# A change to a kernel

A Trainium2 kernel in Tile for eight cores. Each change is traced through the code before it is run; then its result is given, and at the end why.

## The inputs

From the reference program:

~~~python
D_MODEL = 1024
BATCH = 1
SEQ = 1024
DEPTH = 1
N_HEADS_DIFF = 8
HEAD_DIM_DIFF = 64
V_DIM_DIFF = 2 * HEAD_DIM_DIFF
Q_BLOCK = 128
N_HEADS_GLA = 4
KEY_DIM_GLA = D_MODEL // 2 // N_HEADS_GLA
VAL_DIM_GLA = D_MODEL // N_HEADS_GLA
GLA_RANK = 16
GLA_TAU = 16.0
GLA_CHUNK = 64
N_GROUPS = 4
EXPERTS_PER_GROUP = 8
N_EXPERTS = N_GROUPS * EXPERTS_PER_GROUP
TOP_K_IN_GROUP = 2
D_EXPERT = D_MODEL // 2
MOE_BLOCK = 128
LN_EPS = 1e-5
DEEPNORM_ALPHA = (2.0 * DEPTH) ** 0.25
DEEPNORM_BETA = (8.0 * DEPTH) ** -0.25
W_QA = N_HEADS_DIFF * 2 * HEAD_DIM_DIFF
W_KA = N_HEADS_DIFF * 2 * HEAD_DIM_DIFF
W_VA = N_HEADS_DIFF * V_DIM_DIFF
W_QB = N_HEADS_GLA * KEY_DIM_GLA
W_KB = N_HEADS_GLA * KEY_DIM_GLA
W_VB = N_HEADS_GLA * VAL_DIM_GLA
W_GB = N_HEADS_GLA * VAL_DIM_GLA
W_AB = GLA_RANK
W_GATES = 2 * D_MODEL
IN_WIDTHS = (W_QA, W_KA, W_VA, W_QB, W_KB, W_VB, W_GB, W_AB, W_GATES)
D_IN = W_QA + W_KA + W_VA + W_QB + W_KB + W_VB + W_GB + W_AB + W_GATES
~~~

The reference program's inputs, by name, type and shape, before any split over the cores:

~~~text
x: bfloat16 [1, 1024, 1024]
c: bfloat16 [1, 1024]
w_ada: bfloat16 [1, 1024, 6144]
b_ada: bfloat16 [1, 6144]
w_in: bfloat16 [1, 1024, 8208]
b_gates: bfloat16 [1, 2048]
w_alpha: bfloat16 [1, 16, 512]
b_alpha: bfloat16 [1, 512]
lambda_q1: bfloat16 [1, 64]
lambda_k1: bfloat16 [1, 64]
lambda_q2: bfloat16 [1, 64]
lambda_k2: bfloat16 [1, 64]
diff_norm_g: bfloat16 [1, 128]
gla_norm_g: bfloat16 [1, 256]
w_branch_a: bfloat16 [1, 1024, 1024]
w_branch_b: bfloat16 [1, 1024, 1024]
w_out: bfloat16 [1, 1024, 1024]
ln1_g: bfloat16 [1, 1024]
ln1_b: bfloat16 [1, 1024]
w_router_g: bfloat16 [1, 1024, 4]
b_router_g: bfloat16 [1, 4]
w_router_e: bfloat16 [1, 1024, 32]
b_router_e: bfloat16 [1, 32]
w_gate_e: bfloat16 [1, 32, 1024, 512]
w_up_e: bfloat16 [1, 32, 1024, 512]
w_down_e: bfloat16 [1, 32, 512, 1024]
ln2_g: bfloat16 [1, 1024]
ln2_b: bfloat16 [1, 1024]
~~~

## The kernel

This version passes the check below. Parts that the changes do not touch are left out, as marked.

~~~python
from contextlib import ExitStack
from concourse import bass, mybir
from concourse.libnrt import get_dma_mask_from_physical, logical_to_physical_core_id
from concourse.masks import make_identity
from concourse.kernels.custom_comms.mesh import (
    tile_mesh_allgather_device,
    tile_mesh_alltoall_device,
)
G8 = [list(range(8))]
W8 = ("core_a", "core_b", "hbm")
BF = mybir.dt.bfloat16
F16 = mybir.dt.float16
F32 = mybir.dt.float32
I32 = mybir.dt.int32
A = mybir.ActivationFunctionType
OP = mybir.AluOpType
# ... lines 17 to 19 left out
ALPHA = 2.0 ** 0.25
# ... lines 21 to 27 left out
def kernel(tc, ins, outs):
    nc = tc.nc
    V, S, P, T = nc.vector, nc.scalar, nc.gpsimd, nc.tensor
# ... lines 31 to 36 left out
    with es:
        dram = es.enter_context(tc.tile_pool(name="dram", bufs=1, space=bass.MemoryType.DRAM))
        cp = es.enter_context(tc.sbuf_pool(name="const", bufs=1))
        sp2 = es.enter_context(tc.sbuf_pool(name="small2", bufs=2))
        big = es.enter_context(tc.sbuf_pool(name="big", bufs=1))
        ps = es.enter_context(tc.psum_pool(name="ps", bufs=1))
        def B(off_kb, shape, dt, name):
            return big.tile(shape, dt, name=name, offset=int(off_kb * KB))
        def PS(bank, shape, dt, name):
            return ps.tile(shape, dt, name=name, offset=2 * KB * bank)
        mmc = [0]
        def mm(shape, dt=F32):
            mmc[0] ^= 1
            return PS(mmc[0], shape, dt, f"mm{mmc[0]}")
        x_sb = cp.tile([128, 1024], BF, name="x_sb")
        nc.sync.dma_start(out=x_sb[:], in_=ins["x"][0])
# ... lines 53 to 71 left out
        ident = cp.tile([128, 128], BF, name="ident")
        make_identity(nc, ident[:])
# ... lines 74 to 83 left out
        V.tensor_copy(out=cf[:], in_=ccol[:])
        ce = cp.tile([128, 1], F32, name="ce")
        S.activation(ce[:], cf[:], A.Tanh, scale=0.5)
        V.tensor_scalar(out=ce[:], in0=ce[:], scalar1=0.5, scalar2=0.5, op0=OP.mult, op1=OP.add)
        cond = cp.tile([128, 1], BF, name="cond")
        V.tensor_tensor(out=cond[:], in0=cf[:], in1=ce[:], op=OP.mult)
        def ln_stats(src, tag):
            st = sp2.tile([128, 2, 6], F32, name="lnst")
            for hh in range(2):
                V.bn_stats(out=st[:, hh, :], in_=src[:, 512 * hh:512 * hh + 512])
            mv = sp2.tile([128, 2], F32, name="lnmv")
            V.bn_aggr(out=mv[:], in_=st[:].rearrange("p a b -> p (a b)"))
            rs = sp2.tile([128, 1], F32, name="lnrs")
            P.tensor_scalar(out=rs[:], in0=mv[:, 1:2], scalar1=EPS, scalar2=None, op0=OP.add)
            done = P.tensor_tensor(out=rs[:], in0=rs[:], in1=neghalf[:, 0:1], op=OP.pow)
            return mv, rs, done
        mv, rs, ln1_done = ln_stats(x_sb, "ln1")
        xh = B(126.5, [128, 1024], BF, "xh")
        V.tensor_scalar(out=xh[:], in0=x_sb[:], scalar1=mv[:, 0:1], scalar2=rs[:], op0=OP.subtract, op1=OP.mult)
        ps_t = [PS(6, [128, 512], BF, "tp"), PS(1, [128, 512], BF, "mm1")]
        for k in range(8):
            T.transpose(ps_t[k // 4][:, 128 * (k % 4):128 * (k % 4) + 128], xh[:, 128 * k:128 * k + 128], ident[:])
        xhT = B(128.5, [128, 1024], BF, "xhT")
        xh_done = V.tensor_copy(out=xhT[:, 0:512], in_=ps_t[0][:])
        S.copy(xhT[:, 512:1024], ps_t[1][:])
        ps_a = PS(7, [128, 48], F32, "po")
# ... lines 110 to 113 left out
        ps_b = PS(0, [128, 48], BF, "mm0")
        T.transpose(ps_b[:], bada[:], ident[0:48, 0:48])
        V.tensor_copy(out=badT[:], in_=ps_b[:])
        ps_w = PS(0, [128, 512], F32, "mm0")
        for j in range(15):
            T.matmul(ps_w[:], lhsT=ident[:], rhs=x_sb[:, 0:512], start=True, stop=True)
        V.tensor_copy(out=adap[:, 0:16], in_=ps_a[:, 0:16])
# ... lines 121 to 141 left out
        for at, off in ((0, 2048), (128, 4096), (272, 5120)):
# ... lines 143 to 207 left out
        with tc.manual_schedule(engines={ET.Activation, ET.DVE}):
# ... lines 209 to 211 left out
            for k in range(8):
                uk = u[:, :, k, :]
                if k in (2, 6):
                    S.activation(uk, uk, A.Identity, scale=sc1p[:, k:k + 1], bias=adaT[:, k:k + 1])
# ... lines 216 to 271 left out
        live = {}
# ... lines 273 to 284 left out
        def half(hh):
            return slice(512 * hh, 512 * hh + 512)
        def mmt(bank, key, shape, dt=F32):
            live[key] = PS(bank, shape, dt, f"mm{bank}")
            return live[key]
        def chunk(w, key, hh, sl):
            p_ = mmt(sl["mm"][0], (key, hh), [128, 512])
            for k in range(8):
                T.matmul(p_[:], lhsT=w[:, k, :], rhs=u[:, 4 * hh:4 * hh + 4, k, :], start=(k == 0), stop=(k == 7))
        def qk(hh, ks):
            if ks[0] == 0:
                live["q", hh] = PS(2 + hh, [128, 512], F32, f"ckq{hh}")
                live["k", hh] = PS(4 + hh, [128, 512], F32, f"ckk{hh}")
# ... lines 298 to 303 left out
        def _(sl):
            live["ada"] = PS(7, [128, 48], F32, "po")
# ... lines 306 to 317 left out
        def _(sl):
            live["arow0"] = B(152, [128, 1024], F32, "arow0")
            spread_mm(0, sl["mm"])
# ... lines 321 to 324 left out
        def _(hh, sl):
            p_ = live.pop(("q", hh))
            for c in range(2):
                S.activation(qA[c][0:64, half(hh)], p_[64 * c:64 * c + 64, :], A.Copy, scale=0.125)
        @family("evk")
        def _(hh, sl):
            p_ = live.pop(("k", hh))
            for c in range(2):
                if hh == 1:
                    V.tensor_copy(out=kA[c][0:64, half(hh)], in_=p_[64 * c:64 * c + 64, :])
                else:
                    S.copy(kA[c][0:64, half(hh)], p_[64 * c:64 * c + 64, :])
        @family("tok")
        def _(b, sl):
            p_ = mmt(sl["mm"][0], ("tok", b), [128, 512])
# ... lines 340 to 342 left out
        def _(b, sl):
            p_ = live["tok", b]
            S.copy(Vv[:, b, :], p_[:, 0:272])
            t = sp2.tile([128, 128], F32, name="tg")
            S.activation(t[:], p_[:, 272:400], A.Tanh, scale=0.5)
# ... lines 348 to 361 left out
        def _(sl):
            S.activation(lsum[:], lsum[:], A.Exp)
        @task("sv3")
        def _(sl):
            V.tensor_tensor(out=nlam[:], in0=lsum[:, 1:2], in1=lsum[:, 0:1], op=OP.subtract)
# ... lines 367 to 371 left out
        def _(ic, sl):
            i, c = divmod(ic, 10)
            L = 128 * (i + 1)
            if c == 0:
                live["su", i] = sp2.tile([128, 2], F32, name="su")
            p_ = PS(2 + 2 * c, [128, 512 if i < 4 else 1024], F32, f"S{c}")
            nh = (L + 511) // 512
            for hh in range(nh):
                e = min(L, 512 * hh + 512)
                last = hh == nh - 1
                T.matmul(p_[:, 512 * hh:e], lhsT=qA[c][:, 128 * i:128 * i + 128], rhs=kA[c][:, 512 * hh:e], start=True, stop=not last)
                if last:
                    T.matmul(p_[:, L - 128:L], lhsT=ident[:], rhs=cmask[:], start=False, stop=True)
            live["S", ic] = p_
        @family("M")
        def _(ic, sl):
            L = 128 * (ic // 10 + 1)
            nm = sp2.tile([128, 1], F32, name=f"nm{ic % 10}")
            V.tensor_reduce(out=nm[:], in_=live["S", ic][:, 0:L], axis=AX.X, op=OP.max, negate=True)
            live["nm", ic] = nm
        @family("E")
        def _(ic, sl):
# ... lines 394 to 399 left out
            S.activation(pt[:, 0:L], live.pop(("S", ic))[:, 0:L], A.Exp, bias=live.pop(("nm", ic))[:], accum_out=live["su", i][:, c:c + 1])
            live["P", ic] = pt
        @family("BL")
        def _(i, sl):
            L = 128 * (i + 1)
            su = live["su", i]
            r = sp2.tile([128, 2], F32, name="r")
            V.reciprocal(out=r[:], in_=su[:])
            cn = sp2.tile([128, 1], F32, name="cn")
# ... lines 409 to 414 left out
        def _(i, sl):
            lim = sp2.tile([128, 2], F32, name="lim")
            P.tensor_tensor(out=lim[:], in0=big2[:], in1=live.pop(("su", i))[:, 0:1].to_broadcast([128, 2]), op=OP.mult)
            r2 = sp2.tile([128, 1], F32, name="r2")
# ... lines 419 to 421 left out
        def _(i, sl):
            pt_ = PS(6, [128, 1024], BF, "tp")
            at = live.pop(("at", i))
            for j in range(i + 1):
                T.transpose(pt_[:, 128 * j:128 * j + 128], at[:, 128 * j:128 * j + 128], ident[:])
            live["tp", i] = pt_
        @family("C")
        def _(i, sl):
# ... lines 430 to 432 left out
            S.copy(aT[:, 0:L], live.pop(("tp", i))[:, 0:L])
            live["aT", i] = aT
        @family("PV")
        def _(i, sl):
            po = PS(7, [128, 128], F32, "po")
# ... lines 438 to 442 left out
        def _(i, sl):
            lim = live.pop(("lim", i))
            oc = sp2.tile([128, 128], F32, name="oc")
# ... lines 446 to 448 left out
        def _(i, sl):
            jk = sp2.tile([128, 128], F32, name="jk")
            sq = sp2.tile([128, 4], F32, name="sq")
            S.activation(jk[:], live["oc", i][:], A.Square, scale=live["r2", i][:], accum_out=sq[:, 0:1])
# ... lines 453 to 465 left out
        def _(sl):
            p_ = mmt(sl["mm"][0], "dt", [16, 1024], BF)
            for b in range(8):
                T.transpose(p_[:, 128 * b:128 * b + 128], Vv[:, b, 256:272], ident[:])
        @task("da")
        def _(sl):
            live["abT"] = B(174.75, [16, 1024], BF, "abT")
            S.copy(live["abT"][:], live.pop("dt")[:])
        @family("dl")
        def _(hh, sl):
            q_ = mmt(sl["mm"][0], ("dl", hh), [128, 512])
            T.matmul(q_[:], lhsT=walp[:], rhs=live["abT"][:, half(hh)], start=True, stop=True)
        @family("db")
        def _(hh, sl):
            S.activation(az[:, half(hh)], live["dl", hh][:], A.Abs, bias=balf[:])
        @family("dz")
        def _(hh, sl):
            S.activation(z[:, half(hh)], live.pop(("dl", hh))[:], A.Identity, bias=balf[:])
        @task("dlog")
        def _(sl):
            S.activation(az[:], az[:], A.Exp, scale=-1.0)
            S.activation(az[:], az[:], A.Ln, bias=1.0)
        @task("ds1")
        def _(sl):
            V.scalar_tensor_tensor(out=z[:], in0=z[:], scalar=0.0, in1=az[:], op0=OP.min, op1=OP.subtract)
# ... lines 491 to 494 left out
        def _(sl):
            V.tensor_tensor(out=D[:], in0=Gc[:], in1=Gc[:, :, 31:32].to_broadcast([128, 16, 64]), op=OP.subtract)
# ... lines 497 to 500 left out
        def _(sl):
            S.activation(az[:], D[:].rearrange("p c t -> p (c t)"), A.Exp, scale=-1.0 / 16)
        @task("de2")
        def _(sl):
            S.activation(Ac[:], Gc[:, :, 63], A.Exp, scale=1.0 / 16)
            S.activation(Bc[:], D[:, :, 63], A.Exp, scale=1.0 / 16)
            S.activation(Cc[:], Gc[:, :, 31], A.Exp, scale=1.0 / 16)
        @task("de3")
        def _(sl):
            S.activation(z[:], D[:].rearrange("p c t -> p (c t)"), A.Exp, scale=1.0 / 16)
        for j, (nm_, w_) in enumerate((("ga", w_ga), ("gb", w_gb))):
            fams[nm_] = lambda hh, sl, w_=w_, nm_=nm_: chunk(w_, nm_, hh, sl)
            fams[nm_ + "e"] = lambda hh, sl, j=j, nm_=nm_: S.activation(gT[:, 4 * hh:4 * hh + 4, j, :], live.pop((nm_, hh))[:].rearrange("p (b t) -> p b t", t=128), A.Tanh, scale=0.5, bias=bgn[:, j:j + 1])
# ... lines 514 to 516 left out
        def _(hh, sl):
            V.tensor_tensor(out=kd[:, half(hh)], in0=live.pop(("kb", hh))[:], in1=az[:, half(hh)], op=OP.mult)
        @family("qbe")
        def _(hh, sl):
            V.scalar_tensor_tensor(out=qd[:, half(hh)], in0=live.pop(("qb", hh))[:], scalar=128.0 ** -0.5, in1=z[:, half(hh)], op0=OP.mult, op1=OP.mult)
        @family("gf")
        def _(q, sl):
            p_ = mmt(sl["mm"][0], ("gf", q), [128, 512], BF)
            for jj in range(4):
                b = 4 * q + jj
                T.transpose(p_[:, 128 * jj:128 * jj + 128], kd[:, 128 * b:128 * b + 128], ident[:])
        @family("gc")
        def _(q, sl):
# ... lines 530 to 534 left out
            S.copy(live["kt"][:, half(q)], live.pop(("gf", q))[:])
        @family("gk")
        def _(q, sl):
            kt = live["kt"]
            for hh in range(2):
                p_ = mmt(sl["mm"][hh], ("gk", q, hh), [128, 4, 128])
# ... lines 541 to 551 left out
        @family("st")
# ... lines 553 to 564 left out
        def _(q, sl):
            p_ = mmt(sl["mm"][0], ("gi", q), [128, 4, 128])
# ... lines 567 to 575 left out
        def _(q, sl):
            cs = live["cs"]
            p_ = mmt(sl["mm"][0], ("go", q), [128, 2, 128])
# ... lines 579 to 586 left out
        def _(q, sl):
            for jj in range(2):
                jk = sp2.tile([128, 128], F32, name="jk")
                S.activation(jk[:], live["go", q][:, jj, :], A.Square, accum_out=sssq[:, 2 * q + jj:2 * q + jj + 1])
# ... lines 591 to 594 left out
        def _(sl):
            sv_ = sssq[:].rearrange("p (b o) -> p b o", o=1)
            V.tensor_copy(out=SNDb[:, :, 128:129], in_=sv_)
            return V.tensor_tensor(out=SNDb[:, :, 129:130], in0=sv_, in1=SNDb[:, :, 128:129], op=OP.subtract)
# ... lines 599 to 610 left out
"""
        spp = {}
        def spread_mm(q, banks):
            spp[q] = []
            for half_, bank in enumerate(banks):
                p_ = PS(bank, [128, 512], F32, f"mm{bank}")
                for jj in range(4):
                    k = 8 * q + 4 * half_ + jj
                    T.matmul(p_[:, 128 * jj:128 * jj + 128], lhsT=ahi[:, k:k + 1].to_broadcast([128, 128]), rhs=ident[:], start=True, stop=False)
                    T.matmul(p_[:, 128 * jj:128 * jj + 128], lhsT=alo[:, k:k + 1].to_broadcast([128, 128]), rhs=ident[:], start=False, stop=True)
                spp[q].append(p_)
        def spread_out(q, row):
            for half_, p_ in enumerate(spp.pop(q)):
                S.copy(row[:, half(half_)], p_[:])
        def ada_take():
            V.tensor_reduce(out=adaT[:, 16:48], in_=adaR2[:].rearrange("p r j -> p j r"), axis=AX.X, op=OP.add)
            V.tensor_tensor(out=adaT[:, 16:48], in0=adaT[:, 16:48], in1=badT[:, 16:48], op=OP.add)
            V.tensor_scalar(out=adaT[:, 16:24], in0=adaT[:, 16:24], scalar1=0.5, scalar2=None, op0=OP.mult)
            V.tensor_scalar(out=adaT[:, 32:40], in0=adaT[:, 32:40], scalar1=1.0, scalar2=None, op0=OP.add)
            V.tensor_copy(out=ahi[:], in_=adaT[:, 16:48])
            V.tensor_tensor(out=alo[:], in0=adaT[:, 16:48], in1=ahi[:], op=OP.subtract)
        res_slots = {"m": "mm", "P": "P", "a": "at", "A": "aT"}
        with tc.collective(replica_groups=G8, shared_outs=[gts[:], adaR2[:], RCV[:], RCVb[:]], sems=4) as cc:
            sg_, s2, s0, s1 = cc.sems
            @task("gts")
            def _(sl):
                cc.remote_dma_broadcast_einops(gts[:], gT[:].rearrange("p b j t -> p b (j t)"), remote_sem=sg_, rearrange="R P S F -> S P R F")
                cc.remote_dma_broadcast_einops(adaR2[:], adap[:, 16:48], remote_sem=s2, repeat="R p f -> S p R f")
            with tc.manual_schedule(engines={ET.PE, ET.Activation, ET.DVE}):
                @task("adw")
                def _(sl):
                    cc.wait_inc(s2, 16, acquire=[adaR2[:]])
                    cc.wait_inc(sg_, 16, acquire=[gts[:]])
                for entry in ORDER.split():
                    nm, _, slots = entry.partition(":")
                    sl = {}
                    for ch in slots.split("."):
                        if ch:
                            sl[res_slots[ch[0]]] = [int(x) for x in ch[1:]]
                    if nm in tasks:
                        got = tasks[nm](sl)
                    else:
                        fam = nm.rstrip("0123456789")
                        got = fams[fam](int(nm[len(fam):]), sl)
                    if nm == "gs" or fam == "FN":
                        last_dve = got
            cc.remote_dma_broadcast_einops(RCV[:], SND[:], remote_sem=s0, rearrange="R P S F -> S P R F")
            cc.remote_dma_broadcast_einops(RCVb[:], SNDb[:], remote_sem=s1, rearrange="R P S F -> S P R F")
            for t in (wu, wd):
                for g in range(4):
                    tc.keep_in_program_order(P.memset(t[0:1, g, 0, 0:1], 0.0))
            cc.wait_inc(s0, 16, acquire=[RCV[:]])
            cc.wait_inc(s1, 16, acquire=[RCVb[:]])
        rows = {}
        for j, nm in enumerate(["ln1_g", "ln1_b", "ln2_g", "ln2_b"]):
            t = B(144 + 2 * j, [128, 1024], BF, "row_" + nm)
            nc.sync.dma_start(out=t[:], in_=ins[nm][0].partition_broadcast(128))
            rows[nm] = t
        load_expert(wu, "w_up_e", 8)
        load_expert(wd, "w_down_e", 4)
        arow = [live["arow0"]] + [B(152 + 4 * q, [128, 1024], F32, f"arow{q}") for q in range(1, 4)]
        g1row, sh2row, sc2row, g2row = arow
        def spread(q, banks):
            spread_mm(q, banks)
            spread_out(q, arow[q])
        ssq8 = cp.tile([128, 8], F32, name="ssq8")
        rs4 = cp.tile([128, 4], F32, name="rs4")
        diag = B(182, [128, 4, 128], BF, "diag")
        oaT = B(174, [128, 8, 128], BF, "oaT")
        obT = B(176, [128, 8, 128], BF, "obT")
        mixT = B(172, [128, 8, 128], BF, "mixT")
        ta = [B(168 + 2 * q, [128, 4, 128], F32, f"ta{q}") for q in range(2)]
        tb = [B(178 + 2 * q, [128, 4, 128], F32, f"tb{q}") for q in range(2)]
        pab = {}
        cut = 768
        lo_, hi_ = slice(0, cut), slice(cut, 1024)
        def branch(q, j, w, src):
            p_ = PS(2 + 2 * q + j, [128, 4, 128], F32, f"br{q}{j}")
            for jj in range(4):
                n = 4 * q + jj
                for k in range(8):
                    T.matmul(p_[:, jj, :], lhsT=w[:, k, 128 * n:128 * n + 128], rhs=src[:, k, :], start=(k == 0), stop=(k == 7))
            pab[q, j] = p_
        def stats(src, done):
            st = sp2.tile([128, 2, 6], F32, name="lnst")
# ... lines 696 to 701 stand in the diff
            P.tensor_scalar(out=rs[:, 0:1], in0=mv[:, 1:2], scalar1=EPS, scalar2=None, op0=OP.add)
            P.tensor_tensor(out=rs[:, 0:1], in0=rs[:, 0:1], in1=neghalf[:, 0:1], op=OP.pow)
            P.tensor_scalar(out=rs[:, 1:2], in0=mv[:, 0:1], scalar1=rs[:, 0:1], scalar2=-1.0, op0=OP.mult, op1=OP.mult)
            return mv, rs
        def norm_affine(out, src, mv, rs, grow, brow, tmp, split=True):
            if not split:
                for c_ in (half(0), half(1)):
                    V.scalar_tensor_tensor(out=tmp[:, c_], in0=src[:, c_], scalar=mv[:, 0:1], in1=grow[:, c_], op0=OP.subtract, op1=OP.mult)
                    V.scalar_tensor_tensor(out=out[:, c_], in0=tmp[:, c_], scalar=rs[:, 0:1], in1=brow[:, c_], op0=OP.mult, op1=OP.add)
                return
            S.activation(tmp[:, hi_], src[:, hi_], A.Identity, scale=rs[:, 0:1], bias=rs[:, 1:2])
            P.tensor_tensor(out=tmp[:, hi_], in0=tmp[:, hi_], in1=grow[:, hi_], op=OP.mult)
            P.tensor_tensor(out=out[:, hi_], in0=tmp[:, hi_], in1=brow[:, hi_], op=OP.add)
            for c_ in (half(0), slice(512, cut)):
                V.scalar_tensor_tensor(out=tmp[:, c_], in0=src[:, c_], scalar=mv[:, 0:1], in1=grow[:, c_], op0=OP.subtract, op1=OP.mult)
                V.scalar_tensor_tensor(out=out[:, c_], in0=tmp[:, c_], scalar=rs[:, 0:1], in1=brow[:, c_], op0=OP.mult, op1=OP.add)
        with tc.manual_schedule(engines={ET.PE, ET.Activation, ET.DVE}):
            for hf in range(2):
                p_ = PS(6 + hf, [128, 512], BF, f"oat{hf}")
                for jj in range(4):
                    T.transpose(p_[:, 128 * jj:128 * jj + 128], RCV[:, 4 * hf + jj, 0:128], ident[:])
                o_ = oaT[:, 4 * hf:4 * hf + 4, :].rearrange("p k t -> p (k t)")
                if hf == 0:
                    S.copy(o_, p_[:])
                else:
                    V.tensor_copy(out=o_, in_=p_[:])
            branch(0, 0, wba, oaT)
            branch(1, 0, wba, oaT)
            V.tensor_tensor(out=ssq8[:], in0=RCVb[:, :, 128], in1=RCVb[:, :, 129], op=OP.add)
            V.tensor_reduce(out=rs4[:], in_=ssq8[:].rearrange("p (h two) -> p h two", two=2), axis=AX.X, op=OP.add)
            P.tensor_scalar(out=rs4[:], in0=rs4[:], scalar1=1.0 / 256, scalar2=EPS, op0=OP.mult, op1=OP.add)
            rs4_done = P.tensor_tensor(out=rs4[:], in0=rs4[:], in1=neghalf[:], op=OP.pow)
            for h in range(4):
                V.tensor_scalar(out=diag[:, h, :], in0=ident[:], scalar1=rs4[:, h:h + 1], scalar2=None, op0=OP.mult)
            for hf in range(2):
                p_ = PS(6 + hf, [128, 512], F32, f"obt{hf}")
                for jj in range(4):
                    k = 4 * hf + jj
                    T.matmul(p_[:, 128 * jj:128 * jj + 128], lhsT=RCVb[:, k, 0:128], rhs=diag[:, k // 2, :], start=True, stop=True)
                o_ = obT[:, 4 * hf:4 * hf + 4, :].rearrange("p k t -> p (k t)")
                if hf == 0:
                    S.copy(o_, p_[:])
                else:
                    V.tensor_copy(out=o_, in_=p_[:])
            for q in range(2):
                V.scalar_tensor_tensor(out=ta[q][:], in0=gts[:, 4 * q:4 * q + 4, 0:128], scalar=1.0, in1=pab[q, 0][:], op0=OP.add, op1=OP.mult)
            spread(1, (0, 1))
            branch(0, 1, wbb, obT)
            branch(1, 1, wbb, obT)
            for q in range(2):
                V.scalar_tensor_tensor(out=tb[q][:], in0=gts[:, 4 * q:4 * q + 4, 128:256], scalar=1.0, in1=pab[q, 1][:], op0=OP.add, op1=OP.mult)
                V.tensor_tensor(out=mixT[:, 4 * q:4 * q + 4, :], in0=ta[q][:], in1=tb[q][:], op=OP.add)
            spread(2, (6, 7))
            py = [PS(hh, [128, 512], F32, f"mm{hh}") for hh in range(2)]
            for kk, hh in ((0, 0), (0, 1), (4, 0), (4, 1)):
                for k in range(kk, kk + 4):
                    T.matmul(py[hh][:], lhsT=mixT[:, k, :], rhs=wo[:, k, half(hh)], start=(k == 0), stop=(k == 7))
            spread(3, (4, 5))
            h1 = B(178, [128, 1024], F32, "h1")
            def h1_half(hh):
                V.tensor_tensor(out=h1[:, half(hh)], in0=py[hh][:], in1=g1row[:, half(hh)], op=OP.mult)
                V.scalar_tensor_tensor(out=h1[:, half(hh)], in0=x_sb[:, half(hh)], scalar=ALPHA, in1=h1[:, half(hh)], op0=OP.mult, op1=OP.add)
            mv, rs = stats(h1, h1_half)
            x1 = B(168, [128, 1024], F32, "x1")
            norm_affine(x1, h1, mv, rs, rows["ln1_g"], rows["ln1_b"], h1)
            mv, rs = stats(x1, lambda hh: None)
            u2 = B(174, [128, 1024], BF, "u2")
            norm_affine(u2, x1, mv, rs, sc2row, sh2row, h1)
        Wt = cp.tile([128, 8, 4], F32, name="Wt")
        Wt2 = cp.tile([128, 8, 4], F32, name="Wt2")
        Wd = cp.tile([128, 8, 4], F32, name="Wd")
        lg = cp.tile([128, 36], F32, name="lg")
        ngm = cp.tile([128, 1], F32, name="ngm")
        eg = cp.tile([128, 4], F32, name="eg")
        gw = cp.tile([128, 1], F32, name="gw")
        pen = cp.tile([128, 4], F32, name="pen")
        elm = cp.tile([128, 4, 8], F32, name="elm")
        m8 = cp.tile([128, 8], F32, name="m8")
        w12 = cp.tile([128, 4], F32, name="w12")
        u2T = B(172, [128, 8, 128], BF, "u2T")
        tbl = cp.tile([1, 1], F32, name="tbl")
        with tc.collective(replica_groups=G8, shared_outs=[u_all[:, :], Wd[:]], sems=3) as cc:
            s0, s1, s2 = cc.sems
            n0 = cc.remote_dma_broadcast_einops(u_all[:, 0:512], u2[:, 0:512], remote_sem=s0, repeat="R p f -> S (R p) f")
            with tc.manual_schedule(engines={ET.PE, ET.Activation, ET.DVE}):
                for hf in range(2):
                    p_ = PS(6 + hf, [128, 512], BF, f"u2t{hf}")
                    for jj in range(4):
                        k = 4 * hf + jj
                        T.transpose(p_[:, 128 * jj:128 * jj + 128], u2[:, 128 * k:128 * k + 128], ident[:])
                    o_ = u2T[:, 4 * hf:4 * hf + 4, :].rearrange("p k t -> p (k t)")
                    if hf == 0:
                        S.copy(o_, p_[:])
                    else:
                        V.tensor_copy(out=o_, in_=p_[:])
                pl = PS(2, [128, 36], F32, "pl")
# ... lines 798 to 801 left out
                S.activation(eg[:], lg[:, 0:4], A.Exp, bias=ngm[:], accum_out=gw[:])
# ... lines 803 to 806 left out
                V.tensor_tensor(out=w12[:, 2:3], in0=m8[:, 1:2], in1=m8[:, 0:1], op=OP.subtract)
                S.activation(w12[:, 2:3], w12[:, 2:3], A.Exp)
                S.activation(tbl[:], neghalf[0:1, 0:1], A.Silu)
# ... lines 810 to 821 left out
        E_MAX = 3
# ... lines 823 to 834 left out
            ke = cp.tile([128, E_MAX], F32, name="ke")
            P.iota(ke[:], pattern=[[256, E_MAX]], base=-768, channel_multiplier=0, **iota)
            kx = cp.tile([128, 4, 3], F32, name="kx")
            P.iota(kx[:], pattern=[[0, 4], [256, 3]], base=256, channel_multiplier=0, **iota)
            k1 = cp.tile([1, 4], F32, name="k1")
            P.memset(k1[:], 1024.0)
            P.memset(k1[:, 0:1], 0.0)
            one5 = cp.tile([128, 5], F32, name="one5")
            P.memset(one5[:], 1.0)
            vals = cp.tile([128, 8, 4], BF, name="vals")
            P.iota(vals[:, :, 0:1], pattern=[[0, 8], [0, 1]], base=0, channel_multiplier=1, **iota)
            P.iota(vals[:, :, 1:2], pattern=[[128, 8], [0, 1]], base=2048, channel_multiplier=0, **iota)
            nxz = cp.tile([128, 5], F32, name="nxz")
            P.memset(nxz[:], 0.0)
            czz = cp.tile([128, 5], F32, name="czz")
            P.memset(czz[:], 0.0)
        c4 = czz[:, 1:5]
        xg = [B(32 + 2 * j, [128, 1024], BF, f"xg{j}") for j in range(8)]
        xgx = [B(178 + 2 * j, [128, 1024], BF, f"xgx{j}") for j in range(2)]
        xTg = [B(48 + 4 * j, [128, 8, 256], BF, f"xTg{j}") for j in range(2)]
        hT = [B(56 + 2 * j, [128, 4, 256], BF, f"hT{j}") for j in range(2)]
        sgt = [B(60 + j, [128, 2, 256], BF, f"sgt{j}") for j in range(2)]
        yr = [B(62 + 2 * j, [128, 1024], BF, f"yr{j}") for j in range(8)]
        with tc.issue_after(rs4_done.ins):
            for t in xg:
                P.memset(t[:], 0.0)
        pgu = [PS(j, [128, 2, 256], F32, f"pgu{j}") for j in range(4)]
        M = cp.tile([128, 8, 4], BF, name="M")
        wtk = cp.tile([128, 8, 1], F32, name="wtk")
        pcnt = PS(7, [128, 128], F32, "pcnt")
        Mf = M[:].rearrange("p b g -> p (b g)")
        pos = cp.tile([128, 8, 4], F32, name="pos")
        posb = cp.tile([128, 8], F32, name="posb")
        pin = cp.tile([128, 8], F32, name="pin")
        pii = cp.tile([128, 8], I32, name="pii")
        pti = cp.tile([128, 8], F32, name="pti")
        OHp = B(174, [128, 8, 128], BF, "OHp")
        OHi = cp.tile([128, 8, 8], BF, name="OHi")
        Vt = cp.tile([128, 8, 8, 4], BF, name="Vt")
        sidx = cp.tile([128, 8 + 2 * E_MAX], I32, name="sidx")
        wsl = cp.tile([128, 8 + 2 * E_MAX], F32, name="wsl")
        gx = cp.tile([128, 4, 3], F32, name="gx")
        xs = cp.tile([128, 5], F32, name="xs")
        gex = cp.tile([128, E_MAX, 4], F32, name="gex")
        prx = cp.tile([128, E_MAX, 4], F32, name="prx")
        wvx = cp.tile([128, 4], F32, name="wvx")
        fs = cp.tile([128, E_MAX], F32, name="fs")
        fsj = cp.tile([128, 2 * E_MAX], F32, name="fsj")
        dcx = cp.tile([1, 4], F32, name="dcx")
        nex = cp.tile([1, E_MAX], F32, name="nex")
        act = cp.tile([1, 4, 2], F32, name="act")
        ri = cp.tile([1, 16], I32, name="ri")
        rx = cp.tile([1, 16], I32, name="rx")
        r_n, r_t, r_en, r_eg, r_tot = 0, 4, 0, 4, 8
        def slots_of(first, n):
            V.tensor_tensor(out=OHi[:, :, 0:n], in0=first.rearrange("p (o i) -> p o i", o=1).to_broadcast([128, 8, n]), in1=pti[:].rearrange("p (b o) -> p b o", o=1).to_broadcast([128, 8, n]), op=OP.is_equal)
            for q in range(4):
                V.tensor_tensor(out=Vt[:, :, 0:n, q], in0=OHi[:, :, 0:n], in1=vals[:, :, q:q + 1].to_broadcast([128, 8, n]), op=OP.mult)
        def slots_mm(bank, n):
            ps_ = PS(bank, [128, 8, 4], F32, f"pslot{bank}")
            for b in range(8):
                T.matmul(ps_[:, 0:n, :], lhsT=OHp[:, b, :], rhs=Vt[:, b, 0:n], start=(b == 0), stop=(b == 7))
            return ps_
        def slots_done(ps_, lo, n):
            sv = sp2.tile([128, 8, 4], F32, name="sv")
            V.tensor_copy(out=sv[:, 0:n], in_=ps_[:, 0:n])
            V.scalar_tensor_tensor(out=sidx[:, lo:lo + n], in0=sv[:, 0:n, 1], scalar=-2048.0, in1=sv[:, 0:n, 0], op0=OP.add, op1=OP.add)
            V.tensor_tensor(out=wsl[:, lo:lo + n], in0=sv[:, 0:n, 2], in1=sv[:, 0:n, 3], op=OP.add)
        why = "counts lie in 0..1024 by construction"
        def load_pe(col, lo, hi, t=ri):
            return nc.values_load(t[0:1, col:col + 1], engines=[ET.PE], min_val=lo, max_val=hi, skip_runtime_bounds_check_because=why)
        def loads_pe(col, n, lo, hi):
            _, v = nc.values_load_multi_w_load_instructions(ri[0:1, col:col + n], engines=[ET.PE], min_val=lo, max_val=hi, skip_runtime_bounds_check_because=why)
            return v
        scat = []
        def gather(t, i):
            P.indirect_dma_start(out=t[:], out_offset=None, in_=u_all[:, :], in_offset=bass.IndirectOffsetOnAxis(ap=sidx[:, i:i + 1], axis=0), bounds_check=1023, oob_is_err=False)
        def expert_in(tiles, xt):
            for j in range(2):
                p_ = PS(4 + j, [128, 1024], BF, f"tx{j}")
# ... lines 915 to 924 stand in the diff
            return w[:, bass.ds(g, 1), k, sl_].rearrange("p o f -> p (o f)")
        def expert_up(g, n_v, xt, h_):
            rp = T.shape_register(0)
            T.move_shape([rp], [[(1, n_v)]])
            for mh in range(2):
                pg, pu = pgu[2 * mh], pgu[2 * mh + 1]
                for m2 in range(2):
                    m = 2 * mh + m2
                    for dst, w in ((pg, wg), (pu, wu)):
                        for k in range(8):
# ... lines 935 to 958 stand in the diff
                        tc.declare_no_dep(sc_i.ins, group="scatter", reason="disjoint rows")
                    tc.add_to_no_dep_group("scatter", sc_i.ins)
                    scat.append(sc_i)
        py_ = {}
        with tc.manual_schedule(engines={ET.PE, ET.Activation, ET.DVE}):
            for t in pgu:
                S.copy(t[:].rearrange("p a n -> p (a n)"), x_sb[:, 0:512])
            for t in xgx:
                V.memset(t[:], 0.0)
            V.tensor_scalar(out=M[:], in0=Wd[:], scalar1=0.0, scalar2=None, op0=OP.is_gt)
            T.matmul(pcnt[:, 0:32], lhsT=ones[0:1, :], rhs=gb8[:].rearrange("p b g -> p (b g)"), start=True, stop=False, skip_group_check=True)
            T.matmul(pcnt[:, 0:32], lhsT=tri[:], rhs=Mf, start=False, stop=False, skip_group_check=True)
            for d in range(1, 8):
                T.matmul(pcnt[:, 4 * d:32], lhsT=ones[:], rhs=Mf[:, 0:32 - 4 * d], start=False, stop=(d == 7), skip_group_check=True)
            V.tensor_reduce(out=wtk[:, :, 0], in_=Wd[:], axis=AX.X, op=OP.add)
            V.tensor_copy(out=vals[:, :, 2:3], in_=wtk[:])
            V.tensor_tensor(out=vals[:, :, 3:4], in0=wtk[:], in1=vals[:, :, 2:3], op=OP.subtract)
            V.tensor_tensor(out=pos[:], in0=pcnt[:, 0:32].rearrange("p (b g) -> p b g", g=4), in1=M[:], op=OP.mult)
            V.tensor_reduce(out=posb[:], in_=pos[:], axis=AX.X, op=OP.add)
            pc2 = PS(6, [128, 4], F32, "pc2")
            for b in range(8):
                T.matmul(pc2[:], lhsT=ones[:], rhs=Mf[:, 4 * b:4 * b + 4], start=(b == 0), stop=(b == 7))
            V.tensor_scalar(out=pii[:], in0=posb[:], scalar1=-1.0, scalar2=None, op0=OP.add)
            V.tensor_scalar(out=pii[:], in0=pii[:], scalar1=127, scalar2=None, op0=OP.bitwise_and)
            V.tensor_copy(out=pin[:], in_=pii[:])
            V.scalar_tensor_tensor(out=pti[:], in0=posb[:], scalar=-1.0, in1=pin[:], op0=OP.add, op1=OP.subtract)
            slots_of(ift[:], 8)
            for b in range(8):
                V.tensor_scalar(out=OHp[:, b, :], in0=ifr[:], scalar1=pin[:, b:b + 1], scalar2=None, op0=OP.is_equal)
            S.copy(c4, pc2[:])
            slots_done(slots_mm(4, 8), 0, 8)
            for i in range(8):
                gather(xg[i], i)
            cg = czz[0:1, 1:5]
            V.tensor_scalar(out=ri[:, r_n:r_n + 4], in0=cg, scalar1=1.0, scalar2=256.0, op0=OP.max, op1=OP.min)
            V.tensor_tensor(out=act[:], in0=jb[0:1], in1=cg.rearrange("p (g e) -> p g e", e=1).to_broadcast([1, 4, 2]), op=OP.is_lt)
            V.tensor_scalar(out=ri[:, r_t:r_t + 8], in0=act[:].rearrange("p g j -> p (g j)"), scalar1=511.0, scalar2=1.0, op0=OP.mult, op1=OP.add)
            n_v = loads_pe(r_n, 4, 1, 256)
            n_2 = loads_pe(r_t, 8, 1, 512)
            pw_ = PS(5, [128, 512], F32, "pwarm")
            for j in range(7):
                T.matmul(pw_[:], lhsT=ident[:], rhs=x_sb[:, 0:512], start=True, stop=True)
            V.tensor_tensor(out=gx[:], in0=c4.rearrange("p (g o) -> p g o", o=1).to_broadcast([128, 4, 3]), in1=kx[:], op=OP.is_gt)
            V.tensor_reduce(out=nxz[:, 1:5], in_=gx[:], axis=AX.X, op=OP.add)
            V.tensor_tensor_scan(out=xs[:], data0=one5[:], data1=nxz[:], initial=0.0, op0=OP.mult, op1=OP.add)
            V.tensor_tensor(out=gex[:], in0=ie[:], in1=xs[:, 0:4].rearrange("p (o g) -> p o g", o=1).to_broadcast([128, E_MAX, 4]), op=OP.is_ge)
            V.tensor_scalar(out=wvx[:], in0=nxz[:, 0:4], scalar1=-256.0, scalar2=1024.0, op0=OP.mult, op1=OP.add)
            V.tensor_tensor(out=prx[:], in0=gex[:], in1=wvx[:].rearrange("p (o g) -> p o g", o=1).to_broadcast([128, E_MAX, 4]), op=OP.mult)
            V.tensor_reduce(out=fs[:], in_=prx[:], axis=AX.X, op=OP.add)
# ... lines 1008 to 1013 stand in the diff
            for j in range(2):
                gather(xgx[j], 8 + j)
            V.tensor_reduce(out=nex[:], in_=gex[0:1], axis=AX.X, op=OP.add)
            V.tensor_scalar(out=rx[:, r_eg:r_eg + E_MAX], in0=nex[:], scalar1=-1.0, scalar2=None, op0=OP.add)
            V.tensor_tensor(out=dcx[:], in0=cg, in1=czz[0:1, 0:4], op=OP.subtract)
            V.tensor_tensor(out=dcx[:], in0=dcx[:], in1=k1[:], op=OP.add)
            V.tensor_tensor(out=prx[0:1], in0=gex[0:1], in1=dcx[:].rearrange("p (o g) -> p o g", o=1).to_broadcast([1, E_MAX, 4]), op=OP.mult)
            V.tensor_reduce(out=nex[:], in_=prx[0:1], axis=AX.X, op=OP.add)
            V.tensor_tensor(out=nex[:], in0=nex[:], in1=fs[0:1, :], op=OP.subtract)
            V.tensor_scalar(out=rx[:, r_en:r_en + E_MAX], in0=nex[:], scalar1=1.0, scalar2=256.0, op0=OP.max, op1=OP.min)
            V.tensor_copy(out=rx[:, r_tot:r_tot + 1], in_=xs[0:1, 4:5])
            for hh in range(2):
                py_[hh] = PS(6 + hh, [128, 512], F32, f"py{hh}")
            S.copy(py_[0][:], x_sb[:, 0:512])
# ... lines 1028 to 1036 stand in the diff
                for j in range(2):
                    gather(xgx[j], 8 + 2 * e + j)
            expert_in(xgx, xTg[0])
            g_e = load_pe(r_eg + e, 0, 3, rx)
            expert_up(g_e, load_pe(r_en + e, 1, 256, rx), xTg[0], hT[0])
            expert_down(g_e, None, hT[0], yr[2 * e:2 * e + 2], 8 + 2 * e, False)
            if e + 1 < E_MAX:
                with tc.If(units > e + 1):
                    extra(e + 1)
        with tc.If(units > 0):
            extra(0)
        yR = B(32, [128, 8, 1024], BF, "yR")
        h2 = B(178, [128, 1024], F32, "h2")
        ob = B(176, [128, 1024], BF, "ob")
        oall = B(48, [128, 8, 1024], BF, "oall")
        fence_t = cp.tile([1, 8], F32, name="fence_t")
        fence = P.memset(fence_t[:], 0.0)
        for sc_i in scat:
            tc.add_manual_dep(fence.ins, sc_i.ins.name, mybir.DependencyInfo(mybir.DependencyClass.Sync, mybir.DependencyReason.DATA), reason="all rows written")
        with tc.issue_after(fence.ins):
            with tc.collective(replica_groups=G8, shared_outs=[yR[:]], sems=2) as cc:
                sems = cc.sems
                for hh in range(2):
                    cc.remote_dma_broadcast_einops(yR[:, :, half(hh)], y_part[:, half(hh)], remote_sem=sems[hh], rearrange="R (S t) d -> S t R d")
# ... lines 1061 to 1077 stand in the diff
            dst = logical_to_physical_core_id(k.logical - arm_rank)
            return arm_rank, dst, get_dma_mask_from_physical(int(k) % 128, dst)
        def arrivals(k):
            chip = k.logical - k.logical % 8
            dst = logical_to_physical_core_id(chip)
            return sum(get_dma_mask_from_physical(logical_to_physical_core_id(chip + r), dst).bit_count() for r in range(8))
        with tc.collective(replica_groups=G8, shared_outs=[oall[:]], sems=2) as cc:
            sems = cc.sems
            for arm in tc.SwitchCoreId([ET.Pool, ET.SP], n=128):
                rank, dst, mask = route(arm)
                for hh in range(2):
                    cc.remote_dma(oall[:, rank, half(hh)], ob[:, half(hh)], remote_sem=sems[hh], pid=dst % 8, routing_id=arm.pa.rid, dma_engine_mask=mask)
                if rank == 0:
                    for hh in range(2):
                        cc.wait_inc(sems[hh], arrivals(arm), acquire=[oall[:, :, half(hh)]])
                    for hh in range(2):
                        nc.sync.dma_start(out=ov[:, :, half(hh)], in_=oall[:, :, half(hh)])
~~~

## The check

Each version is built for the chip and then run in the instruction-level simulator with its race detector on. The run must end, and the outputs must be finite and agree with the reference within bounds. A version can fail by a data race, a semaphore race, a deadlock, NaN or inf, wrong values, a read of memory that it has not written, or a refusal by the build. The simulator fills memory that was never written with NaN and refuses most reads of bytes that still belong to an earlier tile. Tile gives a tile its slot at its first write; tiles of one tag take their slots in the order in which the code first writes them, while other ready work may be reordered; a deadlock over slots is found when the kernel is built.

## Change 1, to the kernel above

~~~diff
--- before.py
+++ after.py
@@ -696,6 +696,8 @@
             for hh in range(2):
                 done(hh)
                 V.bn_stats(out=st[:, hh, :], in_=src[:, half(hh)])
+            return moments(st)
+        def moments(st):
             mv = sp2.tile([128, 2], F32, name="lnmv")
             V.bn_aggr(out=mv[:], in_=st[:].rearrange("p a b -> p (a b)"))
             rs = sp2.tile([128, 2], F32, name="lnrs2")
@@ -915,10 +917,7 @@
                 for k in range(8):
                     T.transpose(p_[:, 128 * k:128 * k + 128], tiles[j][:, 128 * k:128 * k + 128], ident[:])
                 pv = p_[:].rearrange("p (k t) -> p k t", k=8)
-                if j == 0:
-                    S.copy(xt[:, :, 0:128], pv)
-                else:
-                    V.tensor_copy(out=xt[:, :, 128:256], in_=pv)
+                S.copy(xt[:, :, 128 * j:128 * j + 128], pv)
         def wcol(w, g, k, sl_):
             if isinstance(g, int):
                 return w[:, g, k, sl_]
@@ -935,24 +934,23 @@
                             T.matmul(dst[:, m2, :].shape_from_register(rp), lhsT=wcol(w, g, k, slice(128 * m, 128 * m + 128)), rhs=xt[:, k, :].shape_from_register(rp), start=(k == 0), stop=(k == 7))
                 S.activation(sgt[mh][:], pg[:], A.Silu)
                 V.tensor_tensor(out=h_[:, 2 * mh:2 * mh + 2, :], in0=sgt[mh][:], in1=pu[:], op=OP.mult)
-        def expert_down(g, n2s, h_, tiles, i0, free):
-            for j in range(2):
+        def expert_down(g, n2s, h_, tiles, i0, free, last=False):
+            for j in (1, 0) if last else (0, 1):
                 i = i0 + j
                 if n2s:
                     rp = T.shape_register(1 + j)
                     T.move_shape([rp], [[(1, n2s[j])]])
                 yt = tiles[j]
                 for hh in range(2):
-                    p_ = py_[hh]
+                    p_ = py_[hh] if not last or j else PS(4 + hh, [128, 512], F32, f"pz{hh}")
+                    if last and j == 0:
+                        V.tensor_copy(out=p_[:], in_=x_sb[:, 0:512]) if hh else S.copy(p_[:], x_sb[:, 0:512])
                     for k in range(4):
                         dst, src = p_[:], wcol(wd, g, k, half(hh))
                         if n2s:
                             dst, src = dst.shape_from_register(rp), src.shape_from_register(rp)
                         T.matmul(dst, lhsT=h_[:, k, 128 * j:128 * j + 128], rhs=src, start=(k == 0), stop=(k == 3))
-                    if hh == 0:
-                        S.activation(yt[:, half(hh)], p_[:], A.Copy, scale=wsl[:, i:i + 1])
-                    else:
-                        V.tensor_scalar(out=yt[:, half(hh)], in0=p_[:], scalar1=wsl[:, i:i + 1], scalar2=None, op0=OP.mult)
+                    V.scalar_tensor_tensor(out=yt[:, half(hh)], in0=p_[:], scalar=wsl[:, i:i + 1], in1=g2row[:, half(hh)], op0=OP.mult, op1=OP.mult)
                 sc_i = P.indirect_dma_start(out=y_part[:, :], out_offset=bass.IndirectOffsetOnAxis(ap=sidx[:, i:i + 1], axis=0), in_=yt[:], in_offset=None, bounds_check=1023, oob_is_err=False)
                 if free:
                     if scat:
@@ -1008,6 +1006,8 @@
             V.tensor_tensor(out=fs[:], in0=fs[:], in1=ke[:], op=OP.add)
             V.tensor_tensor(out=fsj[:].rearrange("p (e j) -> p e j", j=2), in0=jb[:, 0:E_MAX, :], in1=fs[:].rearrange("p (e o) -> p e o", o=1).to_broadcast([128, E_MAX, 2]), op=OP.add)
             slots_of(fsj[:], 2 * E_MAX)
+            xa = [B(170 + 2 * q, [128, 1024], BF, f"xa{q}") for q in range(2)]
+            V.tensor_scalar(out=xa[0][:], in0=x1[:], scalar1=ALPHA, scalar2=None, op0=OP.mult)
             expert_in(xg[0:2], xTg[0])
             ps_x = slots_mm(6, 2 * E_MAX)
             slots_done(ps_x, 8, 2 * E_MAX)
@@ -1028,9 +1028,11 @@
             V.tensor_copy(out=py_[1][:], in_=x_sb[:, 0:512])
             for g in range(4):
                 expert_up(g, n_v[g], xTg[g % 2], hT[g % 2])
+                if g == 1:
+                    V.scalar_tensor_tensor(out=xa[1][:], in0=x1[:], scalar=ALPHA, in1=xa[0][:], op0=OP.mult, op1=OP.subtract)
                 if g + 1 < 4:
                     expert_in(xg[2 * g + 2:2 * g + 4], xTg[(g + 1) % 2])
-                expert_down(g, n_2[2 * g:2 * g + 2], hT[g % 2], yr[2 * g:2 * g + 2], 2 * g, True)
+                expert_down(g, n_2[2 * g:2 * g + 2], hT[g % 2], yr[2 * g:2 * g + 2], 2 * g, True, g == 3)
         units = nc.values_load(rx[0:1, r_tot:r_tot + 1], min_val=0, max_val=E_MAX, skip_runtime_bounds_check_because=why)
         def extra(e):
             if e:
@@ -1061,17 +1063,20 @@
                 for hh in range(2):
                     cc.wait_inc(sems[hh], 16, acquire=[yR[:, :, half(hh)]])
         with tc.manual_schedule(engines={ET.PE, ET.Activation, ET.DVE}):
-            py2 = []
+            py2 = [PS(hh, [128, 512], F32, f"mm{hh}") for hh in range(2)]
             for hh in range(2):
-                p_ = PS(hh, [128, 512], F32, f"mm{hh}")
+                for q in range(2):
+                    T.matmul(py2[hh][:], lhsT=ident[:], rhs=xa[q][:, half(hh)], start=(q == 0), stop=False)
+            st = sp2.tile([128, 2, 6], F32, name="lnst")
+            for hh in range(2):
                 for r_ in range(8):
-                    T.matmul(p_[:], lhsT=ident[:], rhs=yR[:, r_, half(hh)], start=(r_ == 0), stop=(r_ == 7))
-                py2.append(p_)
-            def h2_half(hh):
-                V.tensor_tensor(out=h2[:, half(hh)], in0=py2[hh][:], in1=g2row[:, half(hh)], op=OP.mult)
-                V.scalar_tensor_tensor(out=h2[:, half(hh)], in0=x1[:, half(hh)], scalar=ALPHA, in1=h2[:, half(hh)], op0=OP.mult, op1=OP.add)
-            mv, rs = stats(h2, h2_half)
-            norm_affine(ob, h2, mv, rs, rows["ln2_g"], rows["ln2_b"], h2, False)
+                    T.matmul(py2[hh][:], lhsT=ident[:], rhs=yR[:, r_, half(hh)], start=False, stop=(r_ == 7))
+                V.bn_stats(out=st[:, hh, :], in_=py2[hh][:])
+            mv, rs = moments(st)
+            for hh in range(2):
+                c_ = half(hh)
+                V.scalar_tensor_tensor(out=h2[:, c_], in0=py2[hh][:], scalar=mv[:, 0:1], in1=rows["ln2_g"][:, c_], op0=OP.subtract, op1=OP.mult)
+                V.scalar_tensor_tensor(out=ob[:, c_], in0=h2[:, c_], scalar=rs[:, 0:1], in1=rows["ln2_b"][:, c_], op0=OP.mult, op1=OP.add)
         ov = outs[0][0].rearrange("(r p) f -> p r f", p=128)
         def route(k):
             arm_rank = k.logical % 8
~~~

### Trace

1. The diff, in order.
 - `stats` is split: `moments(st)` now holds `bn_aggr` and the `rs` work (tags `lnmv`, `lnrs2`).
 - `expert_in` copies both halves of `xt` on ScalarE.
 - `expert_down` gains `last`. With it, j runs (1, 0), and j == 0 uses new PSUM tiles `pz0`, `pz1` in banks 4 and 5, prefilled by a copy. Evacuation becomes one VectorE `scalar_tensor_tensor` that also multiplies by `g2row`.
 - Two BF tiles `xa0`, `xa1` of [128, 1024] are placed at `170 + 2 * q` KB. `xa[0]` is written before `expert_in(xg[0:2], ...)`, and `xa[1]` at g == 1.
 - The g loop passes `g == 3` as `last`.
 - The tail accumulates `xa` and `yR` into `py2` (banks 0 and 1). `bn_stats` and the normalisation read PSUM directly, and `h2` becomes a temporary.

2. `moments`. `stats` now ends with `return moments(st)`, and the body after `def moments(st):` returns `mv, rs` through the unchanged closing lines. `moments` is defined in the same scope before its first call. The P instructions still read `mv` and write `rs[:, 0:1]` and `rs[:, 1:2]`. The later direct call passes a `st` of the same [128, 2, 6] shape, with both halves written by the two `bn_stats`. Nothing is lost here.

3. `expert_in`. For j = 0 the target is columns 0:128, for j = 1 columns 128:256, the same ranges as before. ScalarE reads PSUM and writes SBUF, which is legal. Each bank 4 + j is written by TensorE and then read by one engine, an ordinary tracked dependency.

4. `expert_down`, normal case. `p_ = py_[hh]` when `last` is False. `scalar_tensor_tensor` has one PSUM tensor `p_`, one SBUF tensor `g2row` and a [128, 1] pointer scalar, so the Trainium skill's limit of one PSUM tensor input for VectorE is kept. `g2row` is `arow[3]`, `B(152 + 4 * 3)` = 164 to 168 KB, written by `spread(3, (4, 5))` well before. Each core scales its expert output by g2 per column. Does that match the earlier product taken after summation? The column factor distributes over the sum, and `ada` comes from adaLN partials reduced on every core by `ada_take`. Whether every core holds the same `g2row` rests on left-out lines. With one batch and `adaR2` broadcast from all ranks, the printed lines show one shared vector.

5. `expert_down` with `last`. At g = 3, j = 1 goes first on `py_[0]`, `py_[1]` (banks 6 and 7). Then j = 0 uses banks 4 and 5. The previous users there are the `tx0`, `tx1` tiles of `expert_in(xg[6:8], ...)` in the g = 2 trip, read out by `S.copy` before g = 3. The prefill `S.copy` for hh = 0 and `V.tensor_copy` for hh = 1 writes all 512 fp32 columns, so the full-width evacuation after a register-sized matmul reads no unwritten bytes. Register index `1 + j` and `n2s[j]` follow j. Slot `i = i0 + j` and `tiles[j]` also follow j, so the order swap moves no row. The `extra` calls omit `last` and stay on `py_`.

6. The `xa` addresses. `B(off_kb, ...)` places a tile at `off_kb * KB`. Neighbours show the unit: `ta` at `168 + 2 * q` holds 4 * 128 * 4 = 2048 bytes per partition and steps by 2; `arow` holds 4096 bytes and steps by 4. So KB is 1024 bytes.
 - `xa[0]`: 1024 * 2 = 2048 bytes at 170, so 170 to 172 KB.
 - `xa[1]`: 172 to 174 KB.
 - `x1 = B(168, [128, 1024], F32, "x1")`: 4096 bytes at 168, so 168 to 172 KB.
 The question is whether `xa[0]` overlays the live `x1`. It does: 170 to 172 KB are the fp32 columns 512 to 1023 of `x1`.

7. Is `x1` dead by then? The first write of `xa[0]` is `V.tensor_scalar(out=xa[0][:], in0=x1[:], ...)`, which itself reads all of `x1`. Then, in the g = 1 trip, `V.scalar_tensor_tensor(out=xa[1][:], in0=x1[:], scalar=ALPHA, in1=xa[0][:], ...)` reads all of `x1` again, together with `xa[0]`. So `x1` still has two readers from there on, one being the very instruction that takes the overlapping bytes, the other depending on its result. No line rebinds `x1` between them.

8. What the allocator makes of that. A tile gets its space at its first write, and space held by an earlier tile is free only after that tile's release, which depends on all its accessors. `xa[0]` needs the release of `x1`. That release needs the `tensor_scalar` writing `xa[0]` and the `scalar_tensor_tensor` writing `xa[1]`. The first cannot run before `xa[0]` has its bytes. The second reads `xa[0]` and stands later on the same VectorE stream inside `manual_schedule`. The wait closes on itself, on every schedule.

9. Might the overlap instead go through as an in-place update? `xa[0]` and `x1` are separate tiles with separate names and dtypes, so it is not one tile updated in place. Were the space handed over without a wait, the second read of `x1` would touch bytes of another tile, and columns 512 to 1023 would be reinterpreted bf16 data; that would be a fault of another kind. The release rule puts the cycle first, at the build.

10. `xa[1]` at 172 to 174 KB overlays `mixT` and `u2T`. `u2T` is last read in the routing matmuls, whose lines are left out, but it is not named in printed code after them. That placement closes; OHp at 174 to 176 KB is not touched either.

11. Tail. `py2[0]` and `py2[1]` take banks 0 and 1 after `pgu0`, `pgu1` have been used by the last expert block. Each group starts with q == 0 and stops at r_ == 7, one group per bank, so the interleaving of hh = 0 and hh = 1 clears no foreign `has_written` bits. `bn_stats` reads PSUM after its own stop. The two VectorE instructions per half use `py2[hh]` and then `h2`, one PSUM input each. The maths matches ALPHA * x1 plus the summed outputs to about bf16-pair precision.

12. Weighing. Everything but the placement of `xa[0]` closes on printed lines. The overlap with `x1` is certain, since both sizes and offsets are printed, and the overwritten tile is read by the overwriting instruction and again later. The expected failure is a slot wait that can never be satisfied, found when the kernel is built. A refused stale read is the less likely alternative.

Verdict before the run: it deadlocks (chance of passing: 4 in 100).

### Result

The version deadlocked.

~~~text
concourse.bass_interp.DeadlockException: Deadlock detected!
Tile yR_2827 (needed by I-2833, InstRemoteDMABroadcastHostgenTriggerAnt from kernel.py::1059) is waiting for a slot of tag 'offset=32768 bytes=16384 bufs=1 align_bytes=32' of pool 'big' (bufs=1); live tiles on the bytes of that tag's free slots: xg4_1708, xg5_1709, xg6_1710, xg7_1711.
Tile xa0_1903 (needed by I-1905, InstTensorScalarPtr from kernel.py::1010) is waiting for a slot of tag 'offset=174080 bytes=2048 bufs=1 align_bytes=32' of pool 'big' (bufs=1); live tiles on the bytes of that tag's free slots: x1_1591.
Tile py0_1954 (needed by I-1956, InstTensorCopy from kernel.py::1027) is waiting for a slot of tag 'offset=12288 bytes=2048 bufs=1 align_bytes=32' of pool 'ps' (bufs=1); all of that tag's slots are held by pslot6_1926.
If the tiles on a line above must be live at the same time, raise bufs= for their tag or give some of them another tag.
If tiles on the same bytes must be live at the same time, give one of them other bytes, for example with offset= or a larger ring window.
Core 0, ins I-1936, InstTensorCopy from kernel.py::902 deadlocked waiting for instruction I-1905, InstTensorScalarPtr from kernel.py::1010 to start in instruction I-1936
Core 0, ins I-1937, InstTensorScalarPtr from kernel.py::903 deadlocked waiting for instruction I-1936, InstTensorCopy from kernel.py::902 to complete in instruction I-1937
Core 0, ins I-1938, InstTensorTensor from kernel.py::904 deadlocked waiting for instruction I-1936, InstTensorCopy from kernel.py::902 to complete in instruction I-1938
Core 0, ins I-1938, InstTensorTensor from kernel.py::904 deadlocked waiting for instruction I-1937, InstTensorScalarPtr from kernel.py::903 to start in instruction I-1938
Core 0, ins I-1941, InstDMACopy from kernel.py::913 deadlocked waiting for instruction I-1937, InstTensorScalarPtr from kernel.py::903 to complete in instruction I-1941
[cut]
~~~

## Trying a fix

Steps 6 to 8 found this: `xa0_1903`, first written by I-1905 at offset 174080 = 170 * 1024, waits for `x1_1591`, which I-1905 and the g == 1 subtraction still read. The `yR` and `py0` lines likely follow from it. The message is cut. The pair needs bytes outside `x1`.

~~~diff
--- before.py
+++ after.py
@@ -1007,5 +1007,5 @@
             V.tensor_tensor(out=fsj[:].rearrange("p (e j) -> p e j", j=2), in0=jb[:, 0:E_MAX, :], in1=fs[:].rearrange("p (e o) -> p e o", o=1).to_broadcast([128, E_MAX, 2]), op=OP.add)
             slots_of(fsj[:], 2 * E_MAX)
-            xa = [B(170 + 2 * q, [128, 1024], BF, f"xa{q}") for q in range(2)]
+            xa = [B(172 + 2 * q, [128, 1024], BF, f"xa{q}") for q in range(2)]
             V.tensor_scalar(out=xa[0][:], in0=x1[:], scalar1=ALPHA, scalar2=None, op0=OP.mult)
             expert_in(xg[0:2], xTg[0])
~~~

`xa[0]` moves to 172 to 174 KB, after `x1` and over `u2T`, likely last read by the routing. `xa[1]` moves to 174 to 176 KB, over `OHp`, whose last reader, `slots_mm(6, 2 * E_MAX)`, precedes the g loop. `ob` starts at 176 KB, so both tiles can live into the tail. What remains is a fault hidden behind the deadlock, such as in the reordered last scatter or the `pz` tiles; that weighs little. Chance of passing: 88 in 100.

The patched version passed the check.

The patched version passes, so no wait for bytes is left that cannot end, and values stay in bounds; it was not run on a chip. The new base cures the fault: the pair no longer touches `x1`, and no part of the change is given up. The placement brings its own waits: `xa[0]` now waits for the last use of `u2T`, and `xa[1]` for the last reads of `OHp`, which precede its first write in the code. The last use of `u2T` was guessed from left-out lines. No other printed place needs mending.

## Why change 1 failed

The rule is Tile's: a tile gets its bytes at its first write, and the bytes of an earlier tile placed over them become free only after all that tile's accesses. A first write that reads the tile it displaces therefore waits for itself. The subtraction at g == 1 closes a second circle: it is an access of `x1` that also needs `xa[0]`. Before the change no later tile was placed on the bytes of `x1` while it was live: it stayed there until `h2_half` read it in the tail.

On a chip. The build stops while the instructions are being ordered, so no program exists and nothing reaches a chip.

The trace in hindsight. The forecast was right, and by the real cause. Steps 6 to 8 decided it and hold. Two side remarks are false. Step 11 gives each of the two VectorE instructions one PSUM input, but the second reads only `h2` and the `ln2_b` row, both in SBUF, beside the scalar `rs`, so it has none. Step 12 says that all but the placement of `xa[0]` closes on printed lines, which steps 4 and 10 themselves contradict.

Step 9's doubt, in-place reuse or a refused stale read, is settled by the message: the allocator waits. Step 4, on whether every core holds the same `g2row`, and step 10, on the last use of `u2T`, rested on left-out lines; the patched version, which keeps the g2 scaling and puts `xa[0]` at 172 KB, supports both.

To carry over. When a change places a tile at a fixed offset, add up its byte range and list every tile still to be read there; a first write can never get its bytes if it reads the tile it overlays, or if another access of that tile must come after it.
